# Layer-0 adaLN modulation: moving the last tensor-engine column groups onto the vector-engine dot-product path, and rescheduling that path through attention and the output projection

A Trainium2 kernel in Tile, reviewed for correctness before it was run.

## The reference

~~~python
import jax, jax.numpy as jnp
from jax import lax
import numpy as np
D_MODEL = 2048
BATCH = 1
SEQ = 256
DEPTH = 2
HEAD_DIM = 64
RWKV_HEADS = 16
NSA_HEADS = 16
D_RWKV = RWKV_HEADS * HEAD_DIM
D_NSA = NSA_HEADS * HEAD_DIM
D_MIX = D_RWKV + D_NSA
DECAY_LORA = 96
AAA_LORA = 96
MV_LORA = 64
GATE_LORA = 256
GN_EPS = 64e-5
NSA_KV_HEADS = 4
NSA_KV = NSA_KV_HEADS * HEAD_DIM
CMP_BLOCK = 32
CMP_STRIDE = 16
CMP_HIDDEN = 256
SEL_BLOCK = 64
N_SELECT = 8
WINDOW = 512
Q_BLOCK = 128
ROPE_THETA = 10000.0
NEG = -1e30
FORCE = 1e4
D_FF = 4 * D_MODEL
LN_EPS = 1e-5
DN_ALPHA = (2 * DEPTH) ** 0.25
DN_BETA = (8 * DEPTH) ** -0.25
RWKV_COLS = 3 * D_RWKV + DECAY_LORA + AAA_LORA + GATE_LORA
NSA_COLS = D_NSA + 6 * NSA_KV + 3 * NSA_HEADS
IN_COLS = RWKV_COLS + NSA_COLS
kernel_name = "hymba_rwkv7_nsa_deepnorm_adaln"
def _layer_norm(x, g, b):
    xf = x.astype(jnp.float32)
    mu = xf.mean(-1, keepdims=True)
    var = jnp.mean(jnp.square(xf - mu), -1, keepdims=True)
    return ((xf - mu) * lax.rsqrt(var + LN_EPS) * g + b).astype(x.dtype)
def _rope(x, pos):
    half = HEAD_DIM // 2
    inv = ROPE_THETA ** (-jnp.arange(half, dtype=jnp.float32) / half)
    ang = pos.astype(jnp.float32)[:, None] * inv[None]
    cos = jnp.cos(ang)[None, :, None, :]
    sin = jnp.sin(ang)[None, :, None, :]
    x1, x2 = x[..., :half], x[..., half:]
    return jnp.concatenate([x1 * cos - x2 * sin, x2 * cos + x1 * sin], -1).astype(x.dtype)
def _token_shift(u):
    return jnp.pad(u, ((0, 0), (1, 0), (0, 0)))[:, :-1]
def _rwkv7_mix(u, v_first, mu, w0, w2, a0, a2, g2, k_k, k_a, r_k, lnx_g, lnx_b, v_res):
    B, T, _ = u.shape
    H, N = RWKV_HEADS, HEAD_DIM
    u = u + (_token_shift(u) - u) * mu
    r, k, v, xw, xa, xg = jnp.split(u, np.cumsum([D_RWKV] * 3 + [DECAY_LORA, AAA_LORA]).tolist(), axis=-1)
    w = -jax.nn.softplus(-(w0 + jnp.tanh(xw) @ w2)) - 0.5
    decay = jnp.exp(-jnp.exp(w.astype(jnp.float32)))
    a = jax.nn.sigmoid(a0 + xa @ a2)
    g = jax.nn.sigmoid(xg) @ g2
    if v_res is None:
        v_first = v
    else:
        v0, v1, v2 = v_res
        v = v + (v_first - v) * jax.nn.sigmoid(v0 + (v @ v1) @ v2)
    heads = lambda z: z.reshape(B, T, H, N).astype(jnp.float32)
    kk = heads(k * k_k)
    kk = kk / jnp.maximum(jnp.sqrt(jnp.sum(kk * kk, -1, keepdims=True)), 1e-12)
    k = k * (1 + (a - 1) * k_a)
    rh, kh, vh, ah, dh = heads(r), heads(k), heads(v), heads(a), heads(decay)
    def step(S, inp):
        r_t, w_t, k_t, v_t, kk_t, a_t = inp
        sa = jnp.einsum('bhvk,bhk->bhv', S, -kk_t)
        S = S * w_t[:, :, None, :] + sa[..., None] * (kk_t * a_t)[:, :, None, :] + v_t[..., None] * k_t[:, :, None, :]
        return S, jnp.einsum('bhvk,bhk->bhv', S, r_t)
    xs = tuple(jnp.moveaxis(z, 1, 0) for z in (rh, dh, kh, vh, kk, ah))
    _, o = lax.scan(step, jnp.zeros((B, H, N, N), jnp.float32), xs)
    o = jnp.moveaxis(o, 0, 1)
    mu_o = o.mean(-1, keepdims=True)
    var_o = jnp.mean(jnp.square(o - mu_o), -1, keepdims=True)
    o = ((o - mu_o) * lax.rsqrt(var_o + GN_EPS)).reshape(B, T, D_RWKV) * lnx_g + lnx_b
    bonus = jnp.sum(rh * kh * r_k, -1, keepdims=True) * vh
    o = (o + bonus.reshape(B, T, D_RWKV)) * g
    return o.astype(u.dtype), v_first
def _overlap_matrix(n_cmp, n_sel):
    pos = np.arange(n_cmp)[:, None] * CMP_STRIDE + np.arange(CMP_BLOCK)[None]
    m = ((pos // SEL_BLOCK)[..., None] == np.arange(n_sel)).sum(1) / CMP_BLOCK
    return jnp.asarray(m, jnp.float32)
def _compress(kv, pos_emb, w1, w2):
    B, T, G, N = kv.shape
    n_cmp = (T - CMP_BLOCK) // CMP_STRIDE + 1
    idx = np.arange(n_cmp)[:, None] * CMP_STRIDE + np.arange(CMP_BLOCK)[None]
    blocks = kv[:, idx] + pos_emb[:, None, :]
    blocks = jnp.transpose(blocks, (0, 3, 1, 2, 4)).reshape(B, G, n_cmp, CMP_BLOCK * N)
    return jax.nn.gelu(blocks @ w1) @ w2
def _nsa_mix(u, cmp_pos, cmp_w1, cmp_w2):
    B, T, _ = u.shape
    H, G, N = NSA_HEADS, NSA_KV_HEADS, HEAD_DIM
    HPG = H // G
    scale = N ** -0.5
    q, k_c, v_c, k_s, v_s, k_w, v_w, gate = jnp.split(u, np.cumsum([D_NSA] + [NSA_KV] * 6).tolist(), axis=-1)
    pos = jnp.arange(T)
    q = _rope(q.reshape(B, T, H, N), pos)
    k_c, k_s, k_w = (_rope(z.reshape(B, T, G, N), pos) for z in (k_c, k_s, k_w))
    v_c, v_s, v_w = (z.reshape(B, T, G, N) for z in (v_c, v_s, v_w))
    qg = q.reshape(B, T, G, HPG, N).transpose(0, 2, 3, 1, 4)
    kc = _compress(k_c, cmp_pos[0], cmp_w1[0], cmp_w2[0])
    vc = _compress(v_c, cmp_pos[1], cmp_w1[1], cmp_w2[1])
    n_cmp = kc.shape[2]
    cmask = (jnp.arange(n_cmp) * CMP_STRIDE + CMP_BLOCK - 1)[None, :] <= pos[:, None]
    s = jnp.einsum('bghtd,bgcd->bghtc', qg, kc).astype(jnp.float32) * scale
    p_cmp = jax.nn.softmax(jnp.where(cmask, s, NEG), -1) * cmask
    o_cmp = jnp.einsum('bghtc,bgcd->bghtd', p_cmp.astype(vc.dtype), vc)
    n_sel = T // SEL_BLOCK
    k_top = min(N_SELECT, n_sel)
    imp = jnp.einsum('bgtc,cs->bgts', p_cmp.sum(2), _overlap_matrix(n_cmp, n_sel))
    blk = jnp.arange(n_sel)[None]
    cur = (pos // SEL_BLOCK)[:, None]
    forced = (blk == 0) | (blk == cur) | (blk == cur - 1)
    causal = blk * SEL_BLOCK <= pos[:, None]
    imp = jnp.where(forced, FORCE, jnp.where(causal, imp, -1.0))
    _, sel_idx = lax.top_k(imp, k_top)
    ks_blocks = k_s.reshape(B, n_sel, SEL_BLOCK, G, N).transpose(0, 3, 1, 2, 4)
    vs_blocks = v_s.reshape(B, n_sel, SEL_BLOCK, G, N).transpose(0, 3, 1, 2, 4)
    kw_pad = jnp.pad(k_w, ((0, 0), (WINDOW, 0), (0, 0), (0, 0)))
    vw_pad = jnp.pad(v_w, ((0, 0), (WINDOW, 0), (0, 0), (0, 0)))
    n_q = T // Q_BLOCK
    q_blocks = qg.reshape(B, G, HPG, n_q, Q_BLOCK, N).transpose(3, 0, 1, 2, 4, 5)
    idx_blocks = sel_idx.reshape(B, G, n_q, Q_BLOCK, k_top).transpose(2, 0, 1, 3, 4)
    b_ix = jnp.arange(B)[:, None, None, None]
    g_ix = jnp.arange(G)[None, :, None, None]
    def block_attn(args):
        qi, qb, ib = args
        t = qi * Q_BLOCK + jnp.arange(Q_BLOCK)
        ksel = ks_blocks[b_ix, g_ix, ib]
        vsel = vs_blocks[b_ix, g_ix, ib]
        kpos = ib[..., None] * SEL_BLOCK + jnp.arange(SEL_BLOCK)
        smask = kpos <= t[:, None, None]
        ss = jnp.einsum('bghqd,bgqkld->bghqkl', qb, ksel).astype(jnp.float32) * scale
        ss = jnp.where(smask[:, :, None], ss, NEG).reshape(B, G, HPG, Q_BLOCK, -1)
        ps = jax.nn.softmax(ss, -1).reshape(B, G, HPG, Q_BLOCK, k_top, SEL_BLOCK)
        o_s = jnp.einsum('bghqkl,bgqkld->bghqd', ps.astype(vsel.dtype), vsel)
        start = qi * Q_BLOCK
        kw = lax.dynamic_slice_in_dim(kw_pad, start, Q_BLOCK + WINDOW, axis=1)
        vw = lax.dynamic_slice_in_dim(vw_pad, start, Q_BLOCK + WINDOW, axis=1)
        spos = start - WINDOW + jnp.arange(Q_BLOCK + WINDOW)
        wmask = (spos[None] <= t[:, None]) & (t[:, None] - spos[None] < WINDOW) & (spos[None] >= 0)
        sw = jnp.einsum('bghqd,bsgd->bghqs', qb, kw).astype(jnp.float32) * scale
        pw = jax.nn.softmax(jnp.where(wmask, sw, NEG), -1)
        o_w = jnp.einsum('bghqs,bsgd->bghqd', pw.astype(vw.dtype), vw)
        return o_s, o_w
    o_slc, o_win = lax.map(block_attn, (jnp.arange(n_q), q_blocks, idx_blocks))
    o_cmp = o_cmp.transpose(0, 3, 1, 2, 4).reshape(B, T, H, N)
    o_slc = o_slc.transpose(1, 0, 4, 2, 3, 5).reshape(B, T, H, N)
    o_win = o_win.transpose(1, 0, 4, 2, 3, 5).reshape(B, T, H, N)
    gate = jax.nn.sigmoid(gate).reshape(B, T, H, 3)
    o = gate[..., 0:1] * o_cmp + gate[..., 1:2] * o_slc + gate[..., 2:3] * o_win
    return o.reshape(B, T, D_NSA).astype(u.dtype)
def setup_inputs(seed: int = 0) -> dict:
    key = jax.random.key(seed)
    keys = iter(jax.random.split(key, 40))
    nrm = lambda shape, s: jax.random.normal(next(keys), shape, jnp.float32) * s
    unif = lambda shape, lo, hi: jax.random.uniform(next(keys), shape, jnp.float32, lo, hi)
    L, D = DEPTH, D_MODEL
    return {
        "x": nrm((BATCH, SEQ, D), 1.0),
        "c": nrm((BATCH, D), 1.0),
        "w_ada": nrm((L, D, 6 * D), 0.2 * D ** -0.5),
        "b_ada": nrm((L, 6 * D), 0.02),
        "w_in": nrm((L, D, IN_COLS), D ** -0.5),
        "rwkv_mu": unif((L, RWKV_COLS), 0.0, 1.0),
        "rwkv_w0": unif((L, D_RWKV), -6.5, -1.5),
        "rwkv_w2": nrm((L, DECAY_LORA, D_RWKV), 0.5 * DECAY_LORA ** -0.5),
        "rwkv_a0": nrm((L, D_RWKV), 0.1),
        "rwkv_a2": nrm((L, AAA_LORA, D_RWKV), 0.5 * AAA_LORA ** -0.5),
        "rwkv_g2": nrm((L, GATE_LORA, D_RWKV), GATE_LORA ** -0.5),
        "rwkv_k_k": 0.85 + nrm((L, D_RWKV), 0.05),
        "rwkv_k_a": 1.0 + nrm((L, D_RWKV), 0.05),
        "rwkv_r_k": nrm((L, RWKV_HEADS, HEAD_DIM), 0.1),
        "rwkv_lnx_g": 1.0 + nrm((L, D_RWKV), 0.05),
        "rwkv_lnx_b": nrm((L, D_RWKV), 0.02),
        "rwkv_v0": nrm((L - 1, D_RWKV), 0.1),
        "rwkv_v1": nrm((L - 1, D_RWKV, MV_LORA), D_RWKV ** -0.5),
        "rwkv_v2": nrm((L - 1, MV_LORA, D_RWKV), 0.5 * MV_LORA ** -0.5),
        "nsa_cmp_pos": nrm((L, 2, CMP_BLOCK, HEAD_DIM), 0.1),
        "nsa_cmp_w1": nrm((L, 2, CMP_BLOCK * HEAD_DIM, CMP_HIDDEN), (CMP_BLOCK * HEAD_DIM) ** -0.5),
        "nsa_cmp_w2": nrm((L, 2, CMP_HIDDEN, HEAD_DIM), CMP_HIDDEN ** -0.5),
        "w_out": nrm((L, D_MIX, D), DN_BETA * D_MIX ** -0.5),
        "ln1_g": 1.0 + nrm((L, D), 0.05),
        "ln1_b": nrm((L, D), 0.02),
        "mlp_w1": nrm((L, D, D_FF), D ** -0.5),
        "mlp_w2": nrm((L, D_FF, D), DN_BETA * D_FF ** -0.5),
        "ln2_g": 1.0 + nrm((L, D), 0.05),
        "ln2_b": nrm((L, D), 0.02),
    }
def reference(x, c, w_ada, b_ada, w_in, rwkv_mu, rwkv_w0, rwkv_w2, rwkv_a0, rwkv_a2, rwkv_g2,
              rwkv_k_k, rwkv_k_a, rwkv_r_k, rwkv_lnx_g, rwkv_lnx_b, rwkv_v0, rwkv_v1, rwkv_v2,
              nsa_cmp_pos, nsa_cmp_w1, nsa_cmp_w2, w_out, ln1_g, ln1_b, mlp_w1, mlp_w2, ln2_g, ln2_b):
    cond = jax.nn.silu(c)
    v_first = None
    for i in range(DEPTH):
        mod = cond @ w_ada[i] + b_ada[i]
        sh_m, sc_m, gt_m, sh_f, sc_f, gt_f = [m[:, None, :] for m in jnp.split(mod, 6, axis=-1)]
        h = x * (1 + sc_m) + sh_m
        u = h @ w_in[i]
        v_res = None if i == 0 else (rwkv_v0[i - 1], rwkv_v1[i - 1], rwkv_v2[i - 1])
        o_rwkv, v_first = _rwkv7_mix(u[..., :RWKV_COLS], v_first, rwkv_mu[i], rwkv_w0[i], rwkv_w2[i],
                                     rwkv_a0[i], rwkv_a2[i], rwkv_g2[i], rwkv_k_k[i], rwkv_k_a[i],
                                     rwkv_r_k[i], rwkv_lnx_g[i], rwkv_lnx_b[i], v_res)
        o_nsa = _nsa_mix(u[..., RWKV_COLS:], nsa_cmp_pos[i], nsa_cmp_w1[i], nsa_cmp_w2[i])
        y = jnp.concatenate([o_rwkv, o_nsa], axis=-1) @ w_out[i]
        x = _layer_norm(DN_ALPHA * x + (1 + gt_m) * y, ln1_g[i], ln1_b[i])
        h = x * (1 + sc_f) + sh_f
        y = jnp.square(jax.nn.relu(h @ mlp_w1[i])) @ mlp_w2[i]
        x = _layer_norm(DN_ALPHA * x + (1 + gt_f) * y, ln2_g[i], ln2_b[i])
    return x
_drawn_inputs = setup_inputs
def setup_inputs(seed=0):
    import zlib
    import numpy as np
    out = dict(_drawn_inputs(seed))
    spreads = {}
    factors = {'rwkv_w2': 8.0,
     'rwkv_a0': 6.341,
     'rwkv_k_k': 6.233,
     'rwkv_k_a': 5.112,
     'rwkv_lnx_g': 5.844,
     'rwkv_lnx_b': 8.0,
     'rwkv_v0': 8.0,
     'nsa_cmp_pos': 5.565}
    for name, (base, spread) in spreads.items():
        noise = np.random.default_rng([zlib.crc32(name.encode()), seed]).standard_normal(out[name].shape)
        drawn = base * np.exp(spread * noise) if base else spread * noise
        out[name] = __import__('jax').numpy.asarray(drawn.astype(out[name].dtype))
    for name, factor in factors.items():
        out[name] = (out[name] * factor).astype(out[name].dtype)
    return out
~~~

## The kernel before

This version passed the check below.

Parts that the change does not touch are left out, as marked.

~~~python
import math
from contextlib import ExitStack, nullcontext
import numpy as np
import concourse.bacc as bacc
import concourse.bass as bass
import concourse.tile as tile
from concourse import mybir
from concourse.bass_utils import run_bass_kernel_spmd
FT = mybir.dt.float32
FR = mybir.dt.float32r
I32 = mybir.dt.int32
AF = mybir.ActivationFunctionType
OP = mybir.AluOpType
PSUM = bass.MemoryType.PSUM
D, T, NL, FF = 2048, 256, 2, 8192
ALPHA = float((2 * NL) ** 0.25)
LN_EPS, GN_EPS = 1e-5, 64e-5
NEG = -1e30
NC_CMP = 15
NS = 20
G1 = 7
LAM = -0.5 * math.exp(-0.5)
KORD = [0, 1, 2, 3, 8, 9, 10, 11, 12, 13, 14, 15, 4, 5, 6, 7]
PAIRS = [(4 * (2 * (j // 4)) + j % 4, 4 * (2 * (j // 4) + 1) + j % 4) for j in range(8)]
VOFF, _o = {}, 0
for _n, _w in (("bada", 96), ("mu", 28), ("w0", 8), ("a0", 8), ("kk", 8), ("ka", 8), ("rk", 8), ("lg", 8), ("lb", 8),
               ("v0", 8), ("l1g", 16), ("l1b", 16), ("l2g", 16), ("l2b", 16)):
    VOFF[_n] = (_o, _w)
    _o += _w
NV = _o
# ... lines 31 to 36 left out
NCST = _o
def constants():
# ... lines 39 to 57 left out
    put("cos", np.tile(np.cos(ang).T, (4, 1)))
    put("sin", np.tile(np.sin(ang).T, (4, 1)))
    s, t = p[:, None] % 64, p[None] % 64
    put("rmask", np.where(p[None] < 64, s < t, s <= t).astype(f))
    put("one", f(1))
    diag = np.where(p[None] <= p[:, None], f(0), f(NEG))
    put("amask", np.concatenate([np.zeros((128, 128), f), diag], 1))
    tt = p[:, None, None] + 128 * np.arange(2)[None, :, None]
    ok = (16 * np.arange(16)[None, None] + 31 <= tt) & (np.arange(16) < NC_CMP)[None, None]
    put("cadd", np.where(ok, f(0), f(NEG)).reshape(128, 32))
    put("cmul", ok.astype(f).reshape(128, 32))
    hi = (p[:, None] // 64 == np.arange(2)[None]).astype(f)
    put("hind", hi)
    put("hind64", hi / f(64))
    put("hm", (p[:, None] // 16 == np.arange(2)[None]).astype(f) / f(2))
    put("o2048", f(1.0 / 2048))
    return c
def lay_out(a):
    f = np.float32
    a = {k: np.asarray(v) for k, v in a.items()}
    out = {"xT": np.ascontiguousarray(a["x"][0].T.reshape(16, 128, T).transpose(1, 0, 2)), "c": a["c"].reshape(1, D)}
    out["wada"] = np.ascontiguousarray(a["w_ada"].transpose(0, 2, 1)).reshape(NL, 96, 128, D)
    w = a["w_ada"][0]
    sel = np.array([i for g in range(8) for o in (0, D) for i in range(o + 256 * g, o + 256 * g + 256)])
    out["wad0"] = w[:, sel].reshape(8, 2, 128, 8, 512).transpose(3, 0, 2, 1, 4).reshape(64, 128, 1024)
    sel = np.array([i for g in range(12) for i in range(4096 + 512 * g, 4096 + 512 * g + 512)])
    out["wad1"] = w[:, sel].reshape(8, 2, 128, 12, 512).transpose(3, 0, 2, 1, 4).reshape(96, 128, 1024)
    out["cT"] = a["c"].reshape(16, 128).T
    RW, NB = 3520, 3520 + 1024
    cols = [list(range(3072, 3168)), list(range(3168, 3264))]
    gate0 = NB + 1536
    gcols = [gate0 + h * 3 + b for j in range(8) for h in PAIRS[j] for b in range(3)]
    order = cols[0] + gcols[:32] + cols[1] + gcols[32:] + [-1] * 16 + list(range(3264, 3520))
    order += list(range(2048, 3072))
    rk = lambda p: list(range(p * 128, p * 128 + 128)) + list(range(1024 + p * 128, 1024 + p * 128 + 128))
    order += [i for p in range(4) for i in rk(p)]
    for i in (0, 1, 2, 4):
        order += list(range(NB + i * 256, NB + i * 256 + 256))
    order += [i for p in range(4, 8) for i in rk(p)]
    order += list(range(NB + 768, NB + 1024)) + list(range(NB + 1280, NB + 1536))
    for j in range(8):
        for h in PAIRS[j]:
            order += list(range(RW + h * 64, RW + h * 64 + 64))
    order = np.array(order)
    assert len(order) == 6144
    w = np.concatenate([a["w_in"], np.zeros((NL, D, 1), f)], 2)[:, :, order]
    def normal(w):
        l, k, n = w.shape
        return w.reshape(l, k // 1024, 8, 128, n // 128, 128).transpose(0, 4, 1, 3, 2, 5).reshape(l, -1, 128, 1024)
    def kout(w, g):
        l, k, n = w.shape
        return w.reshape(l, k // (128 * g), g, 128, n).transpose(0, 1, 3, 2, 4).reshape(l, -1, 128, g * n)
    w0 = w[:1, :, :NS * 128].reshape(1, 8, 2, 128, NS // 4, 2, 256).transpose(0, 1, 4, 3, 5, 2, 6).reshape(1, -1, 128, 1024)
    win = [np.concatenate([w0, normal(w[:1, :, NS * 128:4608])], 1),
           np.concatenate([kout(w[1:, :, :1024], 1), normal(w[1:, :, 1024:4608])], 1)]
    win = [np.concatenate(win, 0), kout(w[..., 4608:5120], 2), normal(w[..., 5120:])]
    out["win"] = np.concatenate(win, 1)
    rows = list(range(1024)) + [1024 + h * 64 + d for j in range(8) for h in PAIRS[j] for d in range(64)]
    w = a["w_out"][:, np.array(rows)].reshape(NL, 16, 128, D)[:, KORD].reshape(NL, D, D)
    out["wout"] = np.concatenate([np.concatenate([normal(w[:1, :, :1024]), kout(w[1:, :, :1024], 1)], 0), normal(w[..., 1024:])], 1)
    w = a["mlp_w1"]
    out["w1"] = np.concatenate([kout(w[..., :1024], 1), normal(w[..., 1024:])], 1)
    w = a["mlp_w2"]
    out["w2"] = np.concatenate([normal(w[:, g * 2048:(g + 1) * 2048]) for g in range(4)], 1)
    ch = lambda v: v.reshape(NL, -1, 128).transpose(0, 2, 1)
    vec = np.zeros((NL, 128, NV), f)
    def put(n, v, l=slice(None)):
# ... lines 125 to 130 left out
    for n, s in (("w0", "w0"), ("a0", "a0"), ("kk", "k_k"), ("ka", "k_a"), ("rk", "r_k"), ("lg", "lnx_g"), ("lb", "lnx_b")):
        put(n, ch(a["rwkv_" + s].reshape(NL, -1)))
    put("v0", a["rwkv_v0"].reshape(8, 128).T, 1)
    for n, s in (("l1g", "ln1_g"), ("l1b", "ln1_b"), ("l2g", "ln2_g"), ("l2b", "ln2_b")):
        put(n, ch(a[s]))
    out["vec"] = vec
    out["cst"] = constants()
    wa2 = np.stack([a["rwkv_w2"].reshape(NL, 96, 8, 128), a["rwkv_a2"].reshape(NL, 96, 8, 128)], 3)
    out["wa2"] = np.ascontiguousarray(wa2.transpose(0, 2, 1, 3, 4)).reshape(NL, 8, 96, 256)
    out["g2"] = np.ascontiguousarray(a["rwkv_g2"].reshape(NL, 2, 128, 8, 128).transpose(0, 3, 2, 1, 4)).reshape(NL, 8, 128, 256)
    out["v1"] = np.ascontiguousarray(a["rwkv_v1"].reshape(8, 128, 64).transpose(1, 0, 2)).reshape(128, 512)
    out["v2"] = np.ascontiguousarray(a["rwkv_v2"].reshape(64, 1024))
    out["cw1"] = np.ascontiguousarray(a["nsa_cmp_w1"].reshape(NL, 2, 4, 4, 128, 256).transpose(0, 1, 2, 4, 3, 5)).reshape(NL, 2, 4, 128, 1024)
    out["cw2"] = np.ascontiguousarray(a["nsa_cmp_w2"].reshape(NL, 2, 2, 128, 64).transpose(0, 3, 1, 2, 4)).reshape(NL, 128, 256)
    pos = a["nsa_cmp_pos"].reshape(NL, 2, 16, 2, 64).transpose(0, 4, 1, 3, 2).reshape(NL, 64, 64)
    out["pos"] = np.concatenate([pos, pos], 1)
    return {k: np.ascontiguousarray(v, dtype=f) for k, v in out.items()}
def tile_trunk(tc, ap, outT, dbg=None):
    nc = tc.nc
    V, A, G, PE, SY = nc.vector, nc.scalar, nc.gpsimd, nc.tensor, nc.sync
    with ExitStack() as ctx:
        sb = ctx.enter_context(tc.tile_pool(name="sb", bufs=1))
        psp = ctx.enter_context(tc.tile_pool(name="psp", bufs=1, space=PSUM))
        drp = ctx.enter_context(tc.tile_pool(name="drp", bufs=1, space=bass.MemoryType.DRAM))
        BUFS = {"S": 52, "OG": 4, "wf": 5, "wh": 4, "wl": 4, "UR": 8, "TM": 8, "BK": 8, "SV": 2, "QB": 5, "ZV": 2, "Us": 2, "rk": 4, "sh": 2,
                "loa": 1, "loc": 1, "sm": 1, "pc": 2, "tya": 6, "tyc": 6, "tyn": 8,}
        def st(tag, shape, dt=FT, name=None):
            if dbg is not None:
                dbg.setdefault("_sz", {})
                dbg["_sz"][tag] = max(dbg["_sz"].get(tag, 0), int(np.prod(shape[1:])) * 4 * BUFS.get(tag, 1))
            return sb.tile(shape, dt, name=name or tag, tag=tag, bufs=BUFS.get(tag, 1))
        def slab(dt=FT, name="slab"):
            return st("S", [128, T], dt, name)
        def mx(th, shape, name="mx"):
            return psp.tile(shape, FT, name=name, tag="mx" + th, bufs=1 if th in "mn" else 2)
        def accb(shape, name="acc", tag="acc"):
            return psp.tile(shape, FT, name=name, tag=tag, bufs=2)
        def tiny(th, n, dt=FT):
            return st("ty" + th, [128, n], dt)
        cst = st("cst", [128, NCST])
        SY.dma_start(cst, ap["cst"])
        cs = lambda n: cst[:, COFF[n][0]:COFF[n][0] + COFF[n][1]]
        ident = cs("ident")
        Dt = st("Dt", [128, 32, 32])
        G.memset(Dt, 0.0)
        ax_d = drp.tile([128, 16, T], FT, name="ax_d")
        v_d = [drp.tile([128, 8, T], FT, name=f"v_d{l}") for l in range(NL)]
        def mm(o, l, r, start=True, stop=True):
            return PE.matmul(o, l, r, start=start, stop=stop, skip_group_check=True)
        def dump(name, t):
            if dbg and name in dbg:
                SY.dma_start(dbg[name], t)
        def split(hi_src, lo_src=None):
# ... lines 184 to 187 left out
        def unit(src):
            wf = st("wf", [128, 1024])
            SY.dma_start(wf, src)
            out = []
            for i in range(2):
                wh, wl = st("wh", [128, 512], FR), st("wl", [128, 512], FR)
                s = slice(i * 512, i * 512 + 512)
                with tc.high_priority(1000000):
                    A.copy(wh, wf[:, s])
                    V.tensor_sub(wl, wf[:, s], wh.bitcast(FT))
                out.append((wh, wl))
            def part(o, n=128):
                s = slice(o % 512, o % 512 + n)
# ... lines 201 to 220 left out
        def kouter(src, u0, xs, evict):
            accs = [accb([128, 2, T], tag=t) for t in ("acc", "acc", "mxc", "mxc")]
            for kt in range(16):
                w = unit(src[u0 + kt])
                for b in range(8):
                    mm3(accs[b // 2][:, b % 2], w(b * 128), xs[kt], kt == 0 and b % 2 == 0, kt == 15)
            with tc.high_priority(500000):
                for b in range(8):
                    evict(b, accs[b // 2][:, b % 2])
        def start(src, hs, ahead, sums):
            lead = (x for g in range(1, 8) for x in ahead(g))
            n, steps, off = 0, 0, 1
            for g in range(8):
                for j, s in enumerate(sums):
                    if j % 2 == 0:
                        w = unit(src[g * len(sums) // 2 + j // 2])
                    bank = accb([128, 2, T], tag=("acc", "mxc", "mxa")[j % 3])
                    for k in range(2):
                        for i in range(2):
                            mm3(bank[:, i], w(j % 2 * 512 + k * 256 + i * 128), hs[2 * g + k], k + i == 0, k == 1)
                            n += 1
                            while steps < off + n // len(sums):
                                next(lead, None)
                                steps += 1
# ... lines 245 to 269 left out
        for l in range(NL):
# ... lines 271 to 273 left out
            mods.append((st(f"mod{l}", [128, 96]), modh))
        def vc(l, n, i=None, w=1):
            o, wd = VOFF[n]
            return vecs[l][:, o:o + wd] if i is None else vecs[l][:, o + i:o + i + w]
        def cond_half(h, after):
            cb, th = st("SV", [128, 1024], name="cond"), st("QB", [128, 1024], name="condt")
            src = ap["c"]
# ... lines 281 to 285 left out
        gate = [None]
        def ada_load(l, b, h):
            wa = st("QB", [128, 1024], name="wa")
            SY.dma_start(wa, ap["wada"][l, b, :, h * 1024:h * 1024 + 1024])
            return l, b, h, wa
        def ada_sum(l, b, h, wa, cb):
            mod, half = mods[l]
            init = vc(l, "bada", b) if h == 0 else half[:, b:b + 1]
# ... lines 294 to 296 left out
        MODG = {n: i * 16 for i, n in enumerate(("sh_m", "sc_m", "gt_m", "sh_f", "sc_f", "gt_f"))}
        def md(l, n, i=0, w=16):
            return mods[l][0][:, MODG[n] + i:MODG[n] + i + w]
        cT, cTt = st("cT", [128, 16]), tiny("n", 16)
# ... lines 301 to 305 left out
        hs = []
        def ada_pe(src, u0, dst, bank, tag, n, gs):
            gv = bank([128, 512], "gv")
            for q in range(4):
# ... lines 310 to 330 left out
        def first(g):
# ... lines 332 to 337 left out
            with tc.high_priority(2000000):
                operands(g, m4, xs)
        def operands(g, m4, xs):
            ks = slice(2 * g, 2 * g + 2)
            V.tensor_add(md(0, "sh_m")[:, ks], m4[:, 0:2], vc(0, "bada", MODG["sh_m"] + 2 * g, 2))
# ... lines 343 to 350 left out
        for l in range(NL):
# ... lines 352 to 422 left out
            def rwkv_a(pi, p, r, k, H):
# ... lines 424 to 451 left out
                bk = st("a9", [128, 4, 3, 64])
                c4 = lambda x: x.rearrange("p (c t) -> p c t", c=4)
                V.scalar_tensor_tensor(ta, ta, 1.0, kkn, op0=OP.add, op1=OP.mult)
                V.scalar_tensor_tensor(bk[:, :, 0], c4(ta), 0.5, c4(Pi), op0=OP.mult, op1=OP.mult)
                V.tensor_mul(bk[:, :, 1], c4(kp), c4(Pi))
                A.copy(bk[64:128, :, 2], bk[64:128, :, 0])
                V.scalar_tensor_tensor(sq, r, vc(l, "rk", pi), kp, op0=OP.mult, op1=OP.mult)
                halves = [(slice(h * 64, h * 64 + 64), slice(64 - h * 64, 128 - h * 64)) for h in range(2)]
                mts = [mx("a", [128, 4, 128], "mt") for h in range(2)]
                for h, (me, ot) in enumerate(halves):
                    ur, tm = st("UR", [128, 4, 128]), st("TM", [128, 4, 128])
                    H["UR"][p][h], H["TM"][p][h] = ur, tm
                    G.memset(tm, 0.0)
                    V.tensor_mul(ur[me, :, 0:64], c4(kkn)[me], P[me, :, 0:64])
                    V.tensor_mul(ur[me, :, 64:128], c4(r)[me], P[me, :, 1:65])
                for c in range(4):
                    for h, (me, ot) in enumerate(halves):
                        mm(mts[h][:, c], bk[me, c, h:h + 2].rearrange("p a b -> p (a b)"), H["UR"][p][h][me, c])
                for h, (me, ot) in enumerate(halves):
                    ur, tm, mt = H["UR"][p][h], H["TM"][p][h], mts[h]
                    rm = cs("rmask")
                    V.tensor_mul(ur[ot], mt[ot], rm[ot, None, :].to_broadcast([64, 4, 128]))
# ... lines 474 to 530 left out
            def rwkv_c(H):
                SV = H["SV"]
# ... lines 533 to 537 left out
                for c in range(4):
                    up = mx("c", [128, 4, 64], "up")
                    for p in range(4):
                        for h in range(2):
                            mm(up[h * 64:h * 64 + 64, p], H["UR"][p][h][:, c, 0:64], SV[h][:, p, c])
                    us = st("Us", [128, 4, 64])
                    A.copy(us, up)
# ... lines 545 to 548 left out
                    ZV = [st(f"ZV", [128, 4, 64]) for _ in range(2)]
# ... lines 550 to 569 left out
                    for p in range(4):
                        for h in range(2):
                            o = op[h * 64:h * 64 + 64, p]
                            mm(o, SV[h][:, p, c], H["UR"][p][h][:, c, 64:128], True, False)
                            mm(o, ZV[h][:, p], H["TM"][p][h][:, c, 64:128], False, True)
                    for p in range(4):
                        A.copy(og[p][:, c * 64:c * 64 + 64], op[:, p])
            def rwkv_out(H, half):
# ... lines 578 to 587 left out
                for p in range(4):
                    og, pi = H["og"][p], half * 4 + p
                    g2 = st("loc", [128, 256], name="g2")
                    SY.dma_start(g2, ap["g2"][l, pi])
                    ex = st("exc", [128, 2, 2, 64])
                    V.tensor_copy(ex, y.rearrange("p (a b) -> p a b", a=2)[:, :, 2 * p:2 * p + 2, None].to_broadcast([128, 2, 2, 64]))
# ... lines 594 to 598 left out
                    V.tensor_mul(og, og, rb[:, 0])
                    V.tensor_scalar(og, og, vc(l, "lg", pi), vc(l, "lb", pi), op0=OP.mult, op1=OP.add)
                    V.tensor_add(og, og, H["bv"][p])
                    mix[pi] = H["bv"][p]
                    V.tensor_mul(mix[pi], og, rb[:, 1])
            def half_in(half):
                H = {"UR": [[None] * 2 for _ in range(4)], "TM": [[None] * 2 for _ in range(4)], "BK": [[None] * 2 for _ in range(4)],
                     "bv": [None] * 4, "SV": [st("SV", [128, 4, 4, 64], name="SV") for _ in range(2)],
                     "PC": st("PC", [128, 4, 4])}
                for p in range(4):
                    pi = half * 4 + p
                    for i in range(2):
                        b = 12 + 2 * pi + i
                        if l > 0 or b >= NS:
                            block(win, 2 * b if half == 0 else 2 * (b + 8), hs, lambda acc: ev0(b, acc))
                        elif b >= 16:
                            ev0(b, sums[b // 2][:, b % 2])
                    rwkv_a(pi, p, rkt.pop(2 * pi), rkt.pop(2 * pi + 1), H)
                return H
            def half_out(half, H):
                rwkv_b(H)
                rwkv_c(H)
                rwkv_out(H, half)
            def mid_ada(g):
                m4 = st("m4", [128, 4])
                if g < G1:
                    yield from ada_pe(ap["wad1"], 8 * g, m4, lambda *a: mx("m", *a), "wf", 2, ["S", "S"])
                else:
                    yield from ada_pe(ap["wad1"], 8 * g, m4, lambda *a: mx("c", *a), "UR", 1, ["QN"])
                o = 32 + 4 * g
                V.tensor_add(mods[0][0][:, o:o + 4], m4, vc(0, "bada", o, 4))
            ada_gen = (x for g in range(12 if l == 0 else 0) for x in mid_ada(g))
            def extra(n):
                for _ in range(n):
                    next(ada_gen, None)
                    done[0] += 1
            def spread(n):
                want[0] += 4 * G1 / (72 - 2 * NS)
                while done[0] < min(int(want[0]), 4 * G1):
                    extra(1)
            want = [0.0]
            fill[0] = spread if l == 0 else None
            half_out(0, half_in(0))
            def rope(acc, rp, dst):
                x = st("n1", [128, T], name="rx")
                A.copy(x, acc)
                mm(rp, cs("rot"), x, False, True)
                V.tensor_mul(x, x, cs("cos"))
                s = st("n2", [128, T], name="rsn")
                V.tensor_mul(s, rp, cs("sin"))
                V.tensor_add(dst, x, s)
            u = 40
            cin = [[None] * 2 for _ in range(2)]
            for kv in range(2):
                for gp in range(2):
                    t = slab(name="cin")
                    cin[kv][gp] = t
                    block(win, u, hs, lambda acc, rp, t=t: rope(acc, rp, t) if kv == 0 else A.copy(t, acc), True)
                    u += 2
            pos = st("pos", [128, 2, 2, 16])
            SY.dma_start(pos, ap["pos"][l].rearrange("p (a b c) -> p a b c", a=2, b=2))
            cw2 = st("cw2", [128, 2, 2, 64])
            SY.dma_start(cw2, ap["cw2"][l].rearrange("p (a b c) -> p a b c", a=2, b=2))
            kcd = st("kcd", [128, 2, 2, 16])
            G.memset(kcd, 0.0)
            vcb = st("vcb", [32, 2, 128])
            def compress_in(kv):
                kcp = st("QN", [128, 16, 4, 16], name="kcp")
                G.memset(kcp[:, :, :, NC_CMP:16], 0.0)
                for g in range(4):
                    rows = slice((g % 2) * 64, (g % 2) * 64 + 64)
                    for jj in range(2):
                        src = cin[kv][g // 2]
                        s = bass.AP(tensor=src.tensor, offset=src[rows, jj:jj + 1].offset, ap=[[src.ap[0][0], 64], [2, 16], [16, NC_CMP]])
                        V.tensor_add(kcp[jj * 64:jj * 64 + 64, :, g, 0:NC_CMP], s, pos[rows, kv, jj, :, None].to_broadcast([64, 16, NC_CMP]))
                return kcp
            def compress(kv, kcp):
                hid = mx("n", [128, 256], "hid")
                for q in range(4):
                    w = st("wf", [128, 4, 256], name="cw1")
                    SY.dma_start(w, ap["cw1"][l, kv, q].rearrange("p (a b) -> p a b", a=4))
                    for j in range(4):
                        o = j % 2 * 64
# ... lines 682 to 712 left out
            for br in range(2):
                for gp in range(2):
                    t = slab(name="Kd")
                    Kd[br][gp] = t
                    block(win, u, hs, lambda acc, rp, t=t: rope(acc, rp, t), True)
                    u += 2
                compress(br, kcp)
# ... lines 720 to 722 left out
            fill[0] = None
            extra(G1 * 4 - done[0])
            u = 72
            va = [accb([128, 512], "va") for _ in range(2)]
# ... lines 727 to 738 left out
            for i in range(2):
                Vt.append([slab(name="Vt") for _ in range(2)])
                for a in range(2):
                    A.copy(Vt[i][a], va[i][:, a * T:a * T + T])
            last_ins, last_max = [None], [None]
            def attend(j, q):
                gp = j // 4
                pc = st("pc", [128, 2, 2, 16])
                s = mx("m", [128, 2, 2, 16], "cs")
                for i in range(2):
                    mm(s[:, i].rearrange("p a b -> p (a b)"), q[:, i * 128:i * 128 + 128], kcd[:, gp].rearrange("p a b -> p (a b)"))
                mask = lambda n: cs(n).rearrange("p (a b) -> p a b", a=2)[:, :, None, :].to_broadcast([128, 2, 2, 16])
                V.tensor_add(pc, s, mask("cadd"))
                pv = pc
                m, sm = tiny("n", 4), tiny("n", 4)
                m4 = m.rearrange("p (a b) -> p a b", a=2)
                V.tensor_reduce(m4, pv, axis=mybir.AxisListType.X, op=OP.max)
                V.tensor_sub(pv, pv, m4[:, :, :, None].to_broadcast([128, 2, 2, 16]))
                A.activation(pv, pv, AF.Exp, scale=0.125)
                s4 = sm.rearrange("p (a b) -> p a b", a=2)
# ... lines 759 to 773 left out
                for br in range(2):
                    ss = [mx("a", [128, 384], "sc") for _ in range(2)]
                    score = lambda h, c, n: mm(ss[h][:, c:c + n], q[rows[h], c:c + 128], Kd[br][gp][rows[h], 0:n])
                    ins = score(0, 0, 128).ins
                    if last_max[0]:
                        tc.add_manual_dep(ins, last_max[0].name, mybir.DependencyInfo(mybir.DependencyClass.Sync, mybir.DependencyReason.DATA), reason="pair")
# ... lines 780 to 783 left out
                    P = st("a9" if br else "sm", [128, 2, 384], name="P")
                    m, z = tiny("n", 4), tiny("n", 4)
                    for h in range(2):
                        for i, (c, n) in enumerate(((0, 128), (128, 256))):
                            last_max[0] = V.tensor_tensor_reduce(P[:, h, c:c + n], ss[h][:, c:c + n], am[:, 256 - n:256], -0.125, 3e38,
                                                   OP.add, OP.min, m[:, 2 * h + i:2 * h + i + 1]).ins
                            A.activation(P[:, h, c:c + n], P[:, h, c:c + n], AF.Exp, bias=m[:, 2 * h + i:2 * h + i + 1], scale=-1.0,
                                         accum_out=z[:, 2 * h + i:2 * h + i + 1])
                    V.reciprocal(z, z)
                    zi = z.rearrange("p (h i) -> p i h", h=2)
                    V.tensor_mul(zi, zi, gj[:, :, :, 1 + br])
                    for h in range(2):
                        V.tensor_scalar(P[:, h, 0:128], P[:, h, 0:128], z[:, 2 * h:2 * h + 1], None, op0=OP.mult)
                        A.mul(P[:, h, 128:384], P[:, h, 128:384], z[:, 2 * h + 1:2 * h + 2])
                    for i in range(2):
                        n = 256 - 128 * i
                        pt = mx("m", [128, 2, n], "pt")
                        for h in range(2):
                            for c in range(n // 128):
                                PE.transpose(pt[:, h, c * 128:c * 128 + 128], P[:, h, 256 * i + c * 128:256 * i + c * 128 + 128], ident)
                        pts = st(f"PT{i}", [128, 2, n], name="pts")
                        last_ins[0] = (A.copy if i == 0 else V.tensor_copy)(pts, pt).ins
                        out = lambda h: mm(o[rows[h], 128 * i:T], Vt[i][br][:, gp * 128 + h * 64:gp * 128 + h * 64 + 64], pts[:, h], False, i == 1)
                        with tc.issue_after(out(0).ins), tc.high_priority(3000000):
                            out(1)
                mix[8 + j] = q
                A.copy(q, o)
            for j in range(8):
                q = st("rk" if j < 4 else "S", [128, T], name="q")
                block(win, u, hs, lambda acc, rp: rope(acc, rp, q), True)
                u += 2
                attend(j, q)
                extra((j + 1) * 4 * (12 - G1) // 8 - j * 4 * (12 - G1) // 8)
            extra(1)
            mix = [split(mix[j]) for j in KORD]
            cc = [cond_half(h, last_ins[0]) for h in range(2)]
            assert u == 96
            if dbg:
                for j in range(16):
                    if f"mixh{l}" in dbg:
                        SY.dma_start(dbg[f"mixh{l}"][:, j], mix[j][0].bitcast(FT))
                        SY.dma_start(dbg[f"mixl{l}"][:, j], mix[j][1].bitcast(FT))
            def norm_start():
                return {"t": [], "s0": None, "sd": None, "sq": None}
            def add_sq(N, d):
                if N["sq"] is None:
                    N["sq"] = st("a3", [128, T], name="sq")
                    A.activation(N["sq"], d, AF.Square)
                else:
                    x = st("a7", [128, T], name="d2")
                    A.activation(x, d, AF.Square)
                    V.tensor_add(N["sq"], N["sq"], x)
            def norm_add(N, t):
                m = len(N["t"])
                N["t"].append(t)
                if m == 1:
                    N["s0"] = st("a1", [128, T], name="s0")
                    V.tensor_add(N["s0"], N["t"][0], t)
                elif 1 < m < 8:
                    V.tensor_add(N["s0"], N["s0"], t)
# ... lines 844 to 870 left out
            def norm_end(N, emit, last=False):
                with tc.high_priority(3000000):
# ... lines 873 to 886 left out
                    AB = mx("m", [128, 2, 2, 128], "AB")
# ... lines 888 to 890 left out
                    if not last:
                        keep_warm(ins, 3)
                fl = lambda x: x.rearrange("p a b -> p (a b)")
                A_, B_ = fl(AB[:, 0]), fl(AB[:, 1])
                if last:
                    cp = st("SV", [128, 2, T], name="ABs")
                    A.copy(cp.rearrange("p a b -> p (a b)"), AB.rearrange("p a i b -> p (a i b)"))
                with tc.manual_schedule(engines={A.engine}) if last else nullcontext():
                    for m in range(16):
                        d = N["t"][m]
                        if last and m % 3 == 2:
                            G.tensor_mul(d, d, cp[:, 0])
                            G.tensor_sub(d, d, cp[:, 1])
                        else:
                            V.tensor_mul(d, d, A_)
                            V.tensor_sub(d, d, B_)
                        emit(m, d)
            def affine(n, g, b, sc, sh):
                dvv = st("dv", [128, 4, 16], name=n)
                o = tiny("n", 16)
                V.tensor_scalar(o, sc, 1.0, None, op0=OP.add)
                V.tensor_mul(dvv[:, 0], g, o)
                V.tensor_mul(dvv[:, 1], b, o)
                V.tensor_add(dvv[:, 1], dvv[:, 1], sh)
                V.tensor_scalar(dvv[:, 2], g, ALPHA, None, op0=OP.mult)
                V.tensor_scalar(dvv[:, 3], b, ALPHA, None, op0=OP.mult)
                return dvv
            def modulated(m, xn, dv4, hs):
                hi, lo, h = slab(FR, "hhi"), slab(FR, "hlo"), st("sh", [128, T + 1], name="h")
                A.activation(hi, xn, AF.Identity, bias=dv4[:, 1, m:m + 1], scale=dv4[:, 0, m:m + 1])
                V.tensor_scalar(h[:, :T], xn, dv4[:, 0, m:m + 1], dv4[:, 1, m:m + 1], op0=OP.mult, op1=OP.add)
                hs.append((hi, lo))
                return V.tensor_sub(lo, h[:, :T], hi.bitcast(FT))
            ada_todo = [(0, b) for b in range(80, 96)] + [(1, b) for b in range(76)] if l == 0 else [(1, b) for b in range(76, 96)]
            ada_todo = [(al, b, h) for al, b in ada_todo for h in range(2)]
            quota = [0.0, len(ada_todo) / 118 if l == 0 else 0.4]
            landed = []
            def some_ada(n, lag=3):
                quota[0] += n * quota[1]
                while quota[0] >= 1 and (ada_todo or landed):
                    quota[0] -= 1
                    if ada_todo:
                        landed.append(ada_load(*ada_todo.pop(0)))
                    if len(landed) > (lag if ada_todo else 0):
                        w = landed.pop(0)
                        ada_sum(*w, cc[w[2]])
            og1 = st("og1", [128, 16])
            V.tensor_scalar(og1, md(l, "gt_m"), 1.0, None, op0=OP.add)
            N = norm_start()
            res = [st("UR", [128, 2, T], name="res") for _ in range(8)]
            def ev_out(m, acc):
                x = st("BK", [128, T], name="axr")
                if l == 0:
                    SY.dma_start(x, ap["xT"][:, m])
                    A.mul(x, x, ALPHA)
                else:
                    SY.dma_start(x, ax_d[:, m])
                t = res[m // 2][:, m % 2]
                V.scalar_tensor_tensor(t, acc, og1[:, m:m + 1], x, op0=OP.mult, op1=OP.add)
                norm_add(N, t)
            if l > 0:
                some_ada(20, 0)
            dv4 = affine("aff1", vc(l, "l1g"), vc(l, "l1b"), md(l, "sc_f"), md(l, "sh_f"))
            wout = ap["wout"][l]
            if l > 0:
                kouter(wout, 0, mix, ev_out)
            for m in range(8 if l > 0 else 0, 16):
                block(wout, 2 * m, mix, lambda acc: ev_out(m, acc), prio=3000000 if m == 15 else 500000)
                if l == 0 and m < 6:
                    some_ada(1)
            hs = []
            def emit1(m, xn):
                gate[0] = modulated(m, xn, dv4, hs).ins
                A.activation(xn, xn, AF.Identity, bias=dv4[:, 3, m:m + 1], scale=dv4[:, 2, m:m + 1])
            norm_end(N, emit1)
            if dbg and f"h{l}" in dbg:
                for m in range(16):
                    SY.dma_start(dbg[f"h{l}"][:, m], hs[m][0].bitcast(FT))
            y = [st("TM", [128, 2, T], name="y") for _ in range(8)]
            og2 = st("og2", [128, 16])
            N = norm_start()
            w1, w2 = ap["w1"][l], ap["w2"][l]
            for g in range(4):
                if g == 3 and l == 0:
                    dv4 = affine("aff2", vc(l, "l2g"), vc(l, "l2b"), md(1, "sc_m"), md(1, "sh_m"))
                hid = [None] * 16
                def ev_hid(b, acc):
                    hi, lo = (st("BK" if b < 4 else "OG" if b < 6 else "rk" if b < 8 else "S", [128, T], FR, n) for n in ("hi", "lo"))
                    t = st(("n1", "n2", "a6", "c6")[b % 4], [128, T], name="relu2")
                    A.activation(t, acc, AF.Relu)
                    A.activation(hi, t, AF.Square)
                    A.activation(t, t, AF.Square)
                    gate[0] = V.tensor_sub(lo, t, hi.bitcast(FT)).ins
                    hid[b] = (hi, lo)
                for b in range(16):
                    if g == 0 and b < 8:
                        if b == 0:
                            kouter(w1, 0, hs, ev_hid)
                        continue
                    block(w1, 2 * (g * 16 + b), hs, lambda acc: ev_hid(b, acc))
                    some_ada(1)
                for m in range(16):
                    yt = y[m // 2][:, m % 2]
                    def ev_y(acc):
                        if g == 0:
                            A.copy(yt, acc)
                        elif g < 3:
                            gate[0] = V.tensor_add(yt, yt, acc).ins
                        else:
                            gate[0] = V.tensor_add(yt, yt, acc).ins
                            if m == 0:
                                V.tensor_scalar(og2, md(l, "gt_f"), 1.0, None, op0=OP.add)
                            t = res[m // 2][:, m % 2]
                            V.scalar_tensor_tensor(t, yt, og2[:, m:m + 1], t, op0=OP.mult, op1=OP.add)
                            norm_add(N, t)
                    block(w2, g * 32 + 2 * m, hid, ev_y, prio=3000000 if g * 16 + m == 63 else 500000)
                    some_ada(1)
            some_ada(1000, 0)
            if l == 0:
                hs = []
                def emit2(m, xn):
                    modulated(m, xn, dv4, hs)
                    A.activation(xn, xn, AF.Identity, bias=dv4[:, 3, m:m + 1], scale=dv4[:, 2, m:m + 1])
                    SY.dma_start(ax_d[:, m], xn)
                norm_end(N, emit2)
            else:
                def emit3(m, xn):
                    A.activation(xn, xn, AF.Identity, bias=vc(l, "l2b", m), scale=vc(l, "l2g", m))
                    SY.dma_start(outT[:, m], xn)
                norm_end(N, emit3, True)
def kernel(**inputs):
    arrays = lay_out(inputs)
    nc = bacc.Bacc("TRN2", target_bir_lowering=False, num_devices=1, dynamic_dma_scratch_size=1024)
    aps = {n: nc.dram_tensor("in_" + n, a.shape, FT, kind="ExternalInput").ap() for n, a in arrays.items()}
    outT = nc.dram_tensor("outT", (128, 16, T), FT, kind="ExternalOutput").ap()
# ... lines 1026 to 1028 left out
    o = np.asarray(r.results[0]["outT"])
    return np.ascontiguousarray(o.transpose(1, 0, 2).reshape(D, T).T)[None]
~~~

## The change

The change cuts the tensor-engine computation of layer 0's later modulation columns to the `G1` = 7 groups that run before attention. The remaining column blocks, from 60 up, join the vector-engine dot products over `wada`. Those dot products now start inside the attention loop, from head pair 2 on, gated behind each pair's last copy. They continue through the output projection, so `affine("aff1", ...)` moves to m == 13, when its scale and shift columns should be ready. The smaller `wad1` also saves weight traffic during attention.

~~~diff
--- before.py
+++ after.py
@@ -79,10 +79,10 @@
     out["wada"] = np.ascontiguousarray(a["w_ada"].transpose(0, 2, 1)).reshape(NL, 96, 128, D)
     w = a["w_ada"][0]
     sel = np.array([i for g in range(8) for o in (0, D) for i in range(o + 256 * g, o + 256 * g + 256)])
     out["wad0"] = w[:, sel].reshape(8, 2, 128, 8, 512).transpose(3, 0, 2, 1, 4).reshape(64, 128, 1024)
-    sel = np.array([i for g in range(12) for i in range(4096 + 512 * g, 4096 + 512 * g + 512)])
-    out["wad1"] = w[:, sel].reshape(8, 2, 128, 12, 512).transpose(3, 0, 2, 1, 4).reshape(96, 128, 1024)
+    sel = np.array([i for g in range(G1) for i in range(4096 + 512 * g, 4096 + 512 * g + 512)])
+    out["wad1"] = w[:, sel].reshape(8, 2, 128, G1, 512).transpose(3, 0, 2, 1, 4).reshape(8 * G1, 128, 1024)
     out["cT"] = a["c"].reshape(16, 128).T
     RW, NB = 3520, 3520 + 1024
     cols = [list(range(3072, 3168)), list(range(3168, 3264))]
     gate0 = NB + 1536
@@ -620,15 +620,12 @@
                 rwkv_c(H)
                 rwkv_out(H, half)
             def mid_ada(g):
                 m4 = st("m4", [128, 4])
-                if g < G1:
-                    yield from ada_pe(ap["wad1"], 8 * g, m4, lambda *a: mx("m", *a), "wf", 2, ["S", "S"])
-                else:
-                    yield from ada_pe(ap["wad1"], 8 * g, m4, lambda *a: mx("c", *a), "UR", 1, ["QN"])
+                yield from ada_pe(ap["wad1"], 8 * g, m4, lambda *a: mx("m", *a), "wf", 2, ["S", "S"])
                 o = 32 + 4 * g
                 V.tensor_add(mods[0][0][:, o:o + 4], m4, vc(0, "bada", o, 4))
-            ada_gen = (x for g in range(12 if l == 0 else 0) for x in mid_ada(g))
+            ada_gen = (x for g in range(G1 if l == 0 else 0) for x in mid_ada(g))
             def extra(n):
                 for _ in range(n):
                     next(ada_gen, None)
                     done[0] += 1
@@ -807,17 +804,37 @@
                         with tc.issue_after(out(0).ins), tc.high_priority(3000000):
                             out(1)
                 mix[8 + j] = q
                 A.copy(q, o)
+            todo = [(0, b) for b in range(32 + 4 * G1, 96)] + [(1, b) for b in range(76)] if l == 0 else [(1, b) for b in range(76, 96)]
+            ada_todo = [(al, b, h) for al, b in todo for h in range(2)]
+            quota = [0.0, (len(ada_todo) - 40) / 112 if l == 0 else 0.4]
+            landed, cc = [], []
+            def some_ada(n, lag=3):
+                quota[0] += n * quota[1]
+                ada_halves(int(quota[0]), lag)
+                quota[0] -= int(quota[0])
+            def ada_halves(n, lag=3):
+                while n > 0 and (ada_todo or landed):
+                    n -= 1
+                    if ada_todo:
+                        landed.append(ada_load(*ada_todo.pop(0)))
+                    if len(landed) > (lag if ada_todo else 0):
+                        w = landed.pop(0)
+                        ada_sum(*w, cc[w[2]])
             for j in range(8):
                 q = st("rk" if j < 4 else "S", [128, T], name="q")
                 block(win, u, hs, lambda acc, rp: rope(acc, rp, q), True)
                 u += 2
                 attend(j, q)
-                extra((j + 1) * 4 * (12 - G1) // 8 - j * 4 * (12 - G1) // 8)
-            extra(1)
+                if l == 0 and j > 1:
+                    gate[0] = last_ins[0]
+                    if j == 2:
+                        cc += [cond_half(h, last_ins[0]) for h in range(2)]
+                    ada_halves(4)
             mix = [split(mix[j]) for j in KORD]
-            cc = [cond_half(h, last_ins[0]) for h in range(2)]
+            if l > 0:
+                cc += [cond_half(h, last_ins[0]) for h in range(2)]
             assert u == 96
             if dbg:
                 for j in range(16):
                     if f"mixh{l}" in dbg:
@@ -920,21 +937,8 @@
                 A.activation(hi, xn, AF.Identity, bias=dv4[:, 1, m:m + 1], scale=dv4[:, 0, m:m + 1])
                 V.tensor_scalar(h[:, :T], xn, dv4[:, 0, m:m + 1], dv4[:, 1, m:m + 1], op0=OP.mult, op1=OP.add)
                 hs.append((hi, lo))
                 return V.tensor_sub(lo, h[:, :T], hi.bitcast(FT))
-            ada_todo = [(0, b) for b in range(80, 96)] + [(1, b) for b in range(76)] if l == 0 else [(1, b) for b in range(76, 96)]
-            ada_todo = [(al, b, h) for al, b in ada_todo for h in range(2)]
-            quota = [0.0, len(ada_todo) / 118 if l == 0 else 0.4]
-            landed = []
-            def some_ada(n, lag=3):
-                quota[0] += n * quota[1]
-                while quota[0] >= 1 and (ada_todo or landed):
-                    quota[0] -= 1
-                    if ada_todo:
-                        landed.append(ada_load(*ada_todo.pop(0)))
-                    if len(landed) > (lag if ada_todo else 0):
-                        w = landed.pop(0)
-                        ada_sum(*w, cc[w[2]])
             og1 = st("og1", [128, 16])
             V.tensor_scalar(og1, md(l, "gt_m"), 1.0, None, op0=OP.add)
             N = norm_start()
             res = [st("UR", [128, 2, T], name="res") for _ in range(8)]
@@ -949,16 +953,17 @@
                 V.scalar_tensor_tensor(t, acc, og1[:, m:m + 1], x, op0=OP.mult, op1=OP.add)
                 norm_add(N, t)
             if l > 0:
                 some_ada(20, 0)
-            dv4 = affine("aff1", vc(l, "l1g"), vc(l, "l1b"), md(l, "sc_f"), md(l, "sh_f"))
             wout = ap["wout"][l]
             if l > 0:
                 kouter(wout, 0, mix, ev_out)
             for m in range(8 if l > 0 else 0, 16):
                 block(wout, 2 * m, mix, lambda acc: ev_out(m, acc), prio=3000000 if m == 15 else 500000)
-                if l == 0 and m < 6:
-                    some_ada(1)
+                if l == 0:
+                    ada_halves(2 if m < 6 else 1 if m < 13 else 0)
+                if m == 13:
+                    dv4 = affine("aff1", vc(l, "l1g"), vc(l, "l1b"), md(l, "sc_f"), md(l, "sh_f"))
             hs = []
             def emit1(m, xn):
                 gate[0] = modulated(m, xn, dv4, hs).ins
                 A.activation(xn, xn, AF.Identity, bias=dv4[:, 3, m:m + 1], scale=dv4[:, 2, m:m + 1])
~~~

## The check

The check is the build for the chip, then a run in the instruction-level simulator with its race detector on. The run must end, and the outputs must be finite and agree with the reference within bounds. The ways it can end:

A. it passes
B. a data race: two accesses to the same memory (SBUF, PSUM or DRAM) that nothing orders, a PSUM bank conflict among them
C. a semaphore race: a wait that different increments can meet, or an increment or clear that is not ordered with a wait and can change what the wait sees
D. deadlock or hang: instructions wait on each other for ever, whether the build finds the cycle, the simulator stops, or the run times out
E. NaN or inf turns up in an output or on the way
F. wrong values: finite, but they differ from the reference by more than the check allows
G. a read of memory that was never written or still holds another tile's data, or an access out of bounds
H. the build refuses the kernel: no space, an operand or instruction that the hardware rules do not allow, or a check of the builder such as low-precision accumulation
I. the chip stops the program with an error

## The review, before the run

**Layout of `wad1`: safe.** 7·512 columns reshape to (8, 2, 128, 7, 512), transpose to (7, 8, 128, 2, 512) and flatten to (56, 128, 1024). `8 * g` for g < 7 stays inside.

**Vector path count, layer 0: safe.** `todo` starts at (0, 60). `aff1` needs blocks up to 79 from this path, which is 20 blocks or 40 halves.
- Attention issues 6·4 = 24 halves, m = 0..5 issues 12, and m = 6..12 issues 7, for 43 loads.
- With `lag=3`, 40 sums precede `affine` at m == 13, exactly enough.
- `aff2` needs 72 + 64 = 136 sums. By g == 3, 88 calls at 184/112 add 144 halves, so about 184 sums are done.
- The `some_ada(1)` calls inside g == 3 drain the rest, and `some_ada(1000, 0)` would take any left over.

**Layer 1: safe.** `some_ada(20, 0)` gives 8 halves, blocks 76..79, before `aff1`.

**Slots: plausible.**
- `QB` has 5 buffers and at most 4 `wa` tiles are live.
- `SV` holds the two `cond` tiles once the second RWKV half has released it. `cc` is filled at j == 2 before its first use.
- Some attention lines are hidden, but nothing visible there uses `SV` or `QB`.

**Ordering: safe.** `gate[0] = last_ins[0]` names an earlier Vector copy (the i == 1 branch), so the edge points backwards and makes no cycle. Tile orders `half`, `mod0` and `wa` from their accesses.

**Numerics: safe.** Blocks 80..95 already used this fp32 path with the same bias and condition.

**Least trusted: the end of `ada_gen`.** `mid_ada` runs `yield from ada_pe(...)` and only then executes `V.tensor_add(mods[0][0][:, o:o + 4], m4, ...)`. That add is emitted by the `next` after the group's last yield.

The body of `ada_pe` is hidden, but three places indicate four yields per group:
- its loop is `for q in range(4)`;
- the budget is `4 * G1`;
- `start` uses `off = 1`, giving 4g + 1 steps at the start of group g, just enough to have run group g's tail.

Seven groups therefore need 29 `next` calls.

The old code made 28 calls by `extra(G1 * 4 - done[0])`, 20 more across the eight head pairs, and a closing `extra(1)`. That is 49 = 12·4 + 1. The change removes both the per-pair calls and `extra(1)`, while the 28-call line stays as it was. `spread` is also capped at `4 * G1`. The generator therefore stays suspended at its 28th yield.

For g = 6, o = 32 + 24 = 56. The add into `mods[0][0][:, 56:60]` is never emitted. The vector path begins at block 60, so it does not cover these columns either. In `MODG`, `sh_f` is 48..63, so shift chunks 8..11 are unwritten.

`affine("aff1", ...)` reads all sixteen columns in `V.tensor_add(dvv[:, 1], dvv[:, 1], sh)`. `mod0` has its own tag and one buffer, so those bytes never belonged to another tile. Tile sees other writes to `mod0` and has no reason to refuse the build. The simulator's fill for unwritten memory is NaN. It enters `dvv[:, 1, 8:12]`, then `hi` and `lo` in `modulated` for m = 8..11. Contraction against `w1` spreads it to every hidden unit and on to the output.

The orphaned `gv` matmuls have no reader, which causes no hang.

The root cause is a read of never-written SBUF. With a NaN fill it most likely surfaces as a non-finite value, though a tool might report the read itself. The forecast would be wrong only if `ada_pe` yielded at most three times per group, and then the old `extra(1)` would have had no purpose.

Chances: A 8%, B 2%, C 1%, D 4%, E 51%, F 4%, G 26%, H 3%, I 1%.

Forecast: E.

## The result

The version read memory that it had not written, or went out of bounds.

~~~text
RuntimeError: Attempt to read data for sbuf tensor mod0_73 (id: 10) accessed memory that's partially uninitialized
~~~

## The repair

A later version passed the same check. Against the failing version:

~~~diff
--- before.py
+++ after.py
@@ -712,19 +712,19 @@
                     t = slab(name="Kd")
                     Kd[br][gp] = t
                     block(win, u, hs, lambda acc, rp, t=t: rope(acc, rp, t), True)
                     u += 2
                 compress(br, kcp)
                 if br == 0:
                     kcp = compress_in(1)
             half_out(1, half_in(1))
             fill[0] = None
-            extra(G1 * 4 - done[0])
+            extra(G1 * 4 + 1 - done[0])
             u = 72
             va = [accb([128, 512], "va") for _ in range(2)]
             for q in range(8):
                 w = unit(win[u + q])
                 for k in range(2):
                     xh, xl = hs[2 * q + k]
                     wh, wl = w(k * 512, 512)
                     for i in range(2):
                         c = slice(i * 128, i * 128 + 128)
~~~

## Why

The fault is one missing step of a generator. `mid_ada(g)` runs `yield from ada_pe(...)` and only afterwards traces `V.tensor_add(mods[0][0][:, o:o + 4], m4, vc(0, "bada", o, 4))`. That add is traced only by the `next` call that follows the group's last yield.

Before the change the generator covered twelve groups. The line `extra(G1 * 4 - done[0])` brought the count to 28 calls. The eight head pairs added 20 more, and `extra(1)` added one, giving 49 = 12 · 4 + 1. The tail of group 6 ran on the first call made inside attention, and the final `extra(1)` ran the tail of group 11.

The change shortened the generator to seven groups and deleted both the calls per head pair and `extra(1)`. The 28-call line was left alone, and `spread` is capped at the same `4 * G1`. At four yields per group, the 28th call stops at the last yield of group 6 and nothing resumes it.

For g = 6, `o = 32 + 4 * g` is 56, so columns 56..59 of `mod0` get no write. The vector path starts at `range(32 + 4 * G1, 96)`, which is block 60, so it does not fill the gap. `MODG` puts `sh_f` at columns 48..63.

`affine("aff1", ...)` reads all sixteen of those columns in `V.tensor_add(dvv[:, 1], dvv[:, 1], sh)`. Twelve are written and four are not, which fits "sbuf tensor mod0_73 (id: 10) accessed memory that's partially uninitialized". The simulator stopped at a read of `mod0`, before any NaN was reported.

The repair changes one line, to `extra(G1 * 4 + 1 - done[0])`. The 29th call resumes group 6, traces its add and exhausts the generator, and `next(ada_gen, None)` absorbs the end. In layer 1 the generator is empty, so this line traces nothing.

This is a cure, because the missing bias-plus-product write now exists. It does not merely hide the read behind a fill. The repaired version passed the same check, and the repair has no unrelated code line.

The message does not name the reading instruction or the columns. The body of `ada_pe` is left out above, so four yields per group is inferred from `for q in range(4)`, the old total of 49 calls and the success of the `+ 1`. The repair leaves the vector path's counts as they were, so a shortage of `sc_f` sums there is not the explanation.

## On a chip

Yes, by the code: nothing writes columns 56..59 of `mod0`, so a chip would use whatever bytes lie there as the shift of chunks 8..11 of layer 0's MLP input, and values would most likely be wrong without any error. No chip run is shown, and nothing shown says what those SBUF bytes would hold.

## The review in hindsight

The review found the cause and chose the wrong letter. Its step "Seven groups therefore need 29 `next` calls", set against the 28-call line, led it to columns 56..59, to `sh_f` and to the read in `affine`. The tool and the repair agree with each of these.

The letter went wrong at "With a NaN fill it most likely surfaces as a non-finite value, though a tool might report the read itself." That assumed the read would be let through and the NaN found later. The review had already written "The root cause is a read of never-written SBUF", and the question was how the check fails first. The read precedes any arithmetic on its result, and G describes that event directly. It got 26% against 51% for E.

A smaller flaw is "The orphaned `gv` matmuls have no reader". Where `ada_pe` reads `gv` and writes `m4` is not visible in the lines above, so this could not be established. The missing write to `mod0` did not depend on it.

## What to carry to other kernels

When work is stepped through a generator, the code after the last yield costs one more `next`: n groups of k yields need n·k + 1 calls. If a change shortens such a generator or removes its later callers, recount the calls and check who runs the last tail.

When a table is filled by two paths, list the columns each really writes and look for a gap at the seam. In this check a read of never-written SBUF was reported at the read itself, ahead of any non-finite result.
